# A change to a kernel

A Trainium2 kernel in raw Bass. Each change is traced through the code before it is run; then its result is given, and at the end why.

## The inputs

From the reference program:

~~~python
D_MODEL = 1024
BATCH = 1
SEQ = 256
DEPTH = 2
GLA_HEADS = 4
GLA_DK = 64
GLA_DV = 128
GLA_KEY = GLA_HEADS * GLA_DK
GLA_VAL = GLA_HEADS * GLA_DV
GATE_RANK = 16
GATE_NORMALIZER = 16.0
CHUNK = 64
CONV_CH = 512
CONV_WIDTH = 31
MIX_WIDTH = GLA_VAL + CONV_CH
IN_COLS = 2 * GLA_KEY + 2 * GLA_VAL + GATE_RANK + 2 * CONV_CH
D_FF = 2816
N_EXPERTS = 8
TOP_K = 2
N_DENSE = (DEPTH + 1) // 2
N_MOE = DEPTH // 2
EPS = 1e-6
kernel_name = "hybrid_gla_conformer_moe_trunk"
_drawn_inputs = setup_inputs
def setup_inputs(seed: int = 0) -> dict:
    key = jax.random.key(seed)
    ks = jax.random.split(key, 24)
    f32 = jnp.float32
    nrm = lambda k, s, sc: jax.random.normal(k, s, f32) * sc
    D = D_MODEL
    return {
        "x": jax.random.normal(ks[0], (BATCH, SEQ, D), f32),
        "ln1_w": 1.0 + nrm(ks[1], (DEPTH, D), 0.02),
        "w_in": nrm(ks[2], (DEPTH, D, IN_COLS), D ** -0.5),
        "w_gate_up": nrm(ks[3], (DEPTH, GATE_RANK, GLA_KEY), GATE_RANK ** -0.5),
        "b_gate": nrm(ks[4], (DEPTH, GLA_KEY), 0.1),
        "gla_norm_w": 1.0 + nrm(ks[5], (DEPTH, GLA_DV), 0.02),
        "conv_w": nrm(ks[6], (DEPTH, CONV_WIDTH, CONV_CH), CONV_WIDTH ** -0.5),
        "conv_b": nrm(ks[7], (DEPTH, CONV_CH), 0.02),
        "cn_w": 1.0 + nrm(ks[8], (DEPTH, CONV_CH), 0.02),
        "cn_b": nrm(ks[9], (DEPTH, CONV_CH), 0.02),
        "w_out": nrm(ks[10], (DEPTH, MIX_WIDTH, D), MIX_WIDTH ** -0.5),
        "ln2_w": 1.0 + nrm(ks[11], (DEPTH, D), 0.02),
        "wd_gate": nrm(ks[12], (N_DENSE, D, D_FF), D ** -0.5),
        "wd_up": nrm(ks[13], (N_DENSE, D, D_FF), D ** -0.5),
        "wd_down": nrm(ks[14], (N_DENSE, D_FF, D), D_FF ** -0.5),
        "w_router": nrm(ks[15], (N_MOE, D, N_EXPERTS), D ** -0.5),
        "we_gate": nrm(ks[16], (N_MOE, N_EXPERTS, D, D_FF), D ** -0.5),
        "we_up": nrm(ks[17], (N_MOE, N_EXPERTS, D, D_FF), D ** -0.5),
        "we_down": nrm(ks[18], (N_MOE, N_EXPERTS, D_FF, D), D_FF ** -0.5),
        "final_norm_w": 1.0 + nrm(ks[19], (D,), 0.02),
    }
def setup_inputs(seed=0):
    import zlib
    import numpy as np
    out = dict(_drawn_inputs(seed))
    spreads = {}
    factors = {}
    for name, (base, spread) in spreads.items():
        noise = np.random.default_rng([zlib.crc32(name.encode()), seed]).standard_normal(out[name].shape)
        drawn = base * np.exp(spread * noise) if base else spread * noise
        out[name] = __import__('jax').numpy.asarray(drawn.astype(out[name].dtype))
    for name, factor in factors.items():
        out[name] = (out[name] * factor).astype(out[name].dtype)
    return out
~~~

## The kernel

This version passes the check below. Parts that the changes do not touch are left out, as marked.

~~~python
from contextlib import ExitStack
import concourse.bass as bass
from concourse import mybir
F32 = mybir.dt.float32
F32R = mybir.dt.float32r
I32 = mybir.dt.int32
U8 = mybir.dt.uint8
ALU = mybir.AluOpType
ACT = mybir.ActivationFunctionType
AX = mybir.AxisListType.X
P = 128
UNIT = 2048
# ... lines 13 to 17 left out
def trunk(nc, x, ln1_w, w_in, w_gate_up, b_gate, gla_norm_w, conv_w, conv_b, cn_w, cn_b, w_out,
          ln2_w, wd_gate, wd_up, wd_down, w_router, we_gate, we_up, we_down, final_norm_w, out):
    _, T, D = x.shape
# ... lines 21 to 26 left out
    DK = KEY // HEADS
    FF = wd_gate.shape[2]
    NE = w_router.shape[2]
    TT, KD, CT, KT = T // P, D // P, CH // P, KEY // P
    HALF = D // 2
# ... lines 32 to 49 left out
    def used(n):
        for l in range(L):
            if BASE[l] <= n < BASE[l] + N_IN:
                return BASE[l] + DONE[l].index(ORDER[l][n - BASE[l]]) + 1
        return n + 1
# ... lines 55 to 64 left out
    at = {what: u for u, what in enumerate(plan)}
    LAST_UNITS = [at["gate", EC - 1, 0], at["up", EC - 1, 0]]
# ... lines 67 to 77 left out
    with ctx:
        def sem(name):
            return ctx.enter_context(nc.semaphore(name))
        def on(stack):
            return lambda name, shape, dt=F32: stack.enter_context(nc.sbuf_tensor(name, shape, dt))
# ... lines 83 to 118 left out
        s0 = ExitStack()
        sc = on(s0)
        sc("beside_h", [P, TT, D])
        tap_rows = sc("tap_rows", [P, L, P])
        pv_rows = sc("pv_rows", [P, P])
        gr_raw = sc("gr_raw", [P, L, KD, RANK])
        rt_raw = sc("rt_raw", [P, KD, NE])
        sc("beside_cu", [P, 2880])
        mask_f = sc("mask_f", [P, 8, P])
        s0.close()
        s1 = ExitStack()
        h = on(s1)("h", [P, TT, D])
        s1.close()
        s2 = ExitStack()
        sm = on(s2)
        qk = sm("qk", [P, 2, KT, T])
        o_sq = qk[:].rearrange("p a k t -> p (a k t)")
        qkE = [sm("qkE", [P, 2, KT, T])[:], lnw[:].rearrange("p (a k t) -> p a k t", a=2, k=KT)]
        og = qkE[0].rearrange("p a k t -> p (a k t)")
        Difs = sm("Difs", [P, 2, KT, T])
        cum = sm("cum", [P, KT, T])
        att = sm("att", [P, 2, 2 * TT, P])
        attx = sm("attx", [P, 2, 2, P])
        v = sm("v", [P, TT, VAL])
        PAD = TAPS - 1
        cu = sm("cu", [P, CT, PAD + T])
        c_sq = cu[:].rearrange("p c t -> p (c t)")[:, 0:CT * T]
        acc = sm("acc", [P, CT, T])
        c_rms = cum[:, 0, :]
        gr_t = Difs[0:RANK, 1, 0, :]
        cgate = acc[:, 2:4, :]
        diag = sm("diag", [P, DIAGS, P])
        o_ss = sm("o_ss", [P, TT * HEADS])
        xT = [Difs[:].rearrange("p a k t -> p (a k t)"), att[:].rearrange("p r a i -> p (r a i)")]
        s2.close()
        s3 = ExitStack()
        sd = on(s3)
        dg = sd("dg", [P, 512])
        dact = sd("dact", [P, 512])
        dT_hi = sd("dT_hi", [P, 2, 2, T], F32R)
        dT_lo = sd("dT_lo", [P, 2, 2, T], F32R)
        s3.close()
        s4 = ExitStack()
        se = on(s4)
        se("beside_h4", [P, TT, D])
        xg = se("xg", [P, D])
        xs_hi, y_hi = (t_hi[:].rearrange("p a b -> p (a b)")[:, D * k:D * (k + 1)] for k in range(2))
        xs_lo, y_lo = (t_lo[:].rearrange("p a b -> p (a b)")[:, D * k:D * (k + 1)] for k in range(2))
        xs_hi, xs_lo = (a.rearrange("p (k j) -> p k j", j=P) for a in (xs_hi, xs_lo))
        eg = se("eg", [P, 512])
        eact = se("eact", [P, 512])
        eT_hi = se("eT_hi", [P, 4, P], F32R)
        eT_lo = se("eT_lo", [P, 4, P], F32R)
        sel = se("sel", [P, TT, P])
        selT = se("selT", [P, T], F32R)
        cur = se("cur", [P, TT])
        mark = se("mark", [P, TT, 3])
        slot_gate = se("slot_gate", [P, 1])
        picked = se("picked", [P, 3])
        rows_at = se("rows_at", [P, 1], I32)
        token_row = se("token_row", [P, T])
        started = se("started", [P, 3])
        rout = se("rout", [P, 24, TT, NE])
        before = se("before", [P, P])
        slot_no = se("slot_no", [P, P])
        s4.close()
        YB = ctx.enter_context(nc.psum_tensor("YB", [P, 4, 512], F32))
        WBS = ctx.enter_context(nc.psum_tensor("WBS", [P, 4, 512], F32))
        WB = [WBS[:, i, :] for i in range(4)]
        last_up_ready = [sem(f"last_up_ready{i}") for i in range(2)]
        raw_ready = [sem(f"raw_ready{i}") for i in range(RAW)]
        x_ready = [sem(f"x_ready{t}") for t in range(TT)]
        first_lnw_ready, first_lnw_turned, first_lnw_columns, first_lnw_spread = (sem(s) for s in (
            "first_lnw_ready", "first_lnw_turned", "first_lnw_columns", "first_lnw_spread"))
        rows_ready, lnw_ready = sem("rows_ready"), sem("lnw_ready")
        gr_ready, small_ready = sem("gr_ready"), sem("small_ready")
        hi_ready, lo_ready, unit_used = sem("hi_ready"), sem("lo_ready"), sem("unit_used")
        first_half_hi, first_half_lo = sem("first_half_hi"), sem("first_half_lo")
        pool_step, consts_ready, turned_rows, params_ready = sem("pool_step"), sem("consts_ready"), sem("turned_rows"), sem("params_ready")
        small_hi, small_lo, router_ready = sem("small_hi"), sem("small_lo"), sem("router_ready")
# ... lines 199 to 204 stand in the diff
        cgate_ready, cu_ready, pads_ready = (sem(s) for s in ("cgate_ready", "cu_ready", "pads_ready"))
        diag_ready, diag_used = sem("diag_ready"), sem("diag_used")
        conv_step = [sem(f"conv_step{c}") for c in range(2)]
        pairs_ready, batch_ready, conv_done, conv_placed, conv_added = (sem(s) for s in (
            "pairs_ready", "batch_ready", "conv_done", "conv_placed", "conv_added"))
        gate_abs, gate_exp, gate_ln, gate_min, gate_sub, cum_ready = (sem(s) for s in ("gate_abs", "gate_exp", "gate_ln", "gate_min", "gate_sub", "cum_ready"))
        qk_ready, v_ready = sem("qk_ready"), sem("v_ready")
        dif_ready, decay_ready, qkE_ready, level_done, level_read = (sem(s) for s in (
            "dif_ready", "decay_ready", "qkE_ready", "level_done", "level_read"))
        coarse_read = sem("coarse_read")
        o_done, o_squared, o_summed, o_rooted, o_inverted, og_ready, o_gated, o_turned, mix_hi, mix_lo = (sem(s) for s in (
            "o_done", "o_squared", "o_summed", "o_rooted", "o_inverted", "og_ready", "o_gated", "o_turned", "mix_hi", "mix_lo"))
        c_summed, c_centred, c_squared, c_varied, c_rooted, c_inverted, c_scaled, c_silu, c_hi, c_lo = (sem(s) for s in (
            "c_summed", "c_centred", "c_squared", "c_varied", "c_rooted", "c_inverted", "c_scaled", "c_silu", "c_hi", "c_lo"))
        dgate_ready, dact_ready, dT_hi_ready, dT_lo_ready = (sem(s) for s in ("dgate_ready", "dact_ready", "dT_hi_ready", "dT_lo_ready"))
        counts_done, xs_half_ready, xs_lo_half_ready = sem("counts_done"), sem("xs_half_ready"), sem("xs_lo_half_ready")
        y_half_done, end_hi, end_lo, end_scaled, end_root = (sem(s) for s in ("y_half_done", "end_hi", "end_lo", "end_scaled", "end_root"))
        d_turned = sem("d_turned")
        logits_done, route_step, lead_exp, choice_ready, places_done, meta_ready, lead_ready = (sem(s) for s in (
            "logits_done", "route_step", "lead_exp", "choice_ready", "places_done", "meta_ready", "lead_ready"))
        cur_ready, sel_ready, gathered, xs_hi_ready, xs_lo_ready = (sem(s) for s in (
            "cur_ready", "sel_ready", "gathered", "xs_hi_ready", "xs_lo_ready"))
        picked_ready = sem("picked_ready")
        egate_ready, eact_ready, eT_done, eT_hi_ready, eT_lo_ready = (sem(s) for s in (
            "egate_ready", "eact_ready", "eT_done", "eT_hi_ready", "eT_lo_ready"))
        y_hi_ready, y_lo_ready, scattered, quad_added, selT_done, selT_ready = (sem(s) for s in (
            "y_hi_ready", "y_lo_ready", "scattered", "quad_added", "selT_done", "selT_ready"))
        out_stored = sem("out_stored")
        h_stored, rows_ready_at, xg_ready, xg_turned = sem("h_stored"), sem("rows_ready_at"), sem("xg_ready"), sem("xg_turned")
        rows_taken = sem("rows_taken")
        h_rows = nc.dram_tensor("h_rows", [T, D], F32, kind="Internal").ap()
        y_rows = nc.dram_tensor("y_rows", [1 + 2 * T, D], F32, kind="Internal").ap()
        STORED = NE - 1
        SUM_AT = [14, 16, 17, 18, 24, 26, 28, 29]
        TABLES_AT = [14, 16, 17, 18, 20]
        zeros_stored, y_stored, y_loaded, y_summed, dest_ready = (sem(s) for s in (
            "zeros_stored", "y_stored", "y_loaded", "y_summed", "dest_ready"))
        block = ctx.enter_context(nc.Block())
        LEVELS = [P, 64, 32, 16, 8, 4, 2, 1, 0]
        COARSE, FINE = 4, 5
        COARSE_READS = [2, 4, 8, 16]
        PV_BG, PV_CB, PV_CW, PV_CBB, PV_GN = 0, KT, KT + CT, KT + 2 * CT, KT + 3 * CT
        DVE_CONV = [(c, w) for w in range(TAPS) for c in (0, 1)]
        APART = 16
        PAIRS = TAPS - (APART - 1)
        PE_CONV = [(c, w) for c in (3, 2) for w in range(APART - 1, TAPS)]
        BY_SCALAR, BATCH = PAIRS, PAIRS // 2
        IN_BANK = {"V0": 0, "V1": 3, "CA0": 1, "CB0": 2, "CA1": 1, "CB1": 2, "G0": 0, "G1": 1}
        SUM_BANK, SQUARE_BANK = [0, 1], [2, 3]
        TURN_BANKS = [[0, 1, 2, 3], [0, 1, 1, 3], [0, 1, 1, 2], [0, 1, 2, 3]]
        def in_bank(name):
            return YB[:, 2 + "QK".index(name), :] if name in "QK" else WB[IN_BANK[name]]
        def turn_bank(j, q):
            return WB[TURN_BANKS[j][q]]
        def o_banks(k):
            return WBS[:, k:k + 2, :].rearrange("p a c -> p (a c)")
        def slot_use(n):
            return n % RAW, n // RAW + 1
        def ring(item):
            return RING if item is None or isinstance(item, int) else MOE_RING
        def tap_pairs(l):
            return gr_mem[:, 0, l, 0:4 * PAIRS].rearrange("p (b w c) -> p b w c", b=2, c=2)
        def ident64(l):
            return gr_mem[:, 1, l, 0:64]
        def pair_batch(n):
            return t_mem[:, n, HEADS * T:(HEADS + CT) * T].rearrange("p (w b j) -> p w b j", b=2, j=64)
        def hi_slot(n, item=None):
            return (n - MOE0 + (N_FF * item if isinstance(item, int) else 0)) % ring(item)
        wg_v = we_gate[0].rearrange("e (k p) f -> e p k f", p=P)
        wu_v = we_up[0].rearrange("e (k p) f -> e p k f", p=P)
        wd_v = we_down[0].rearrange("e (k p) n -> e p k n", p=P)
        @block.sync
        def _(sp):
            def small(l):
                sp.dma_start(tap_rows[0:TAPS * CT, l, :], conv_w[l].rearrange("w (c p) -> (w c) p", p=P)).then_inc(rows_ready, 16)
                for src, at0, k in ((b_gate, PV_BG, KT), (conv_b, PV_CB, CT), (cn_w, PV_CW, CT), (cn_b, PV_CBB, CT), (gla_norm_w, PV_GN, 1)):
                    r = l * NPV + at0
                    sp.dma_start(pv_rows[r:r + k, :], src[l].rearrange("(c p) -> c p", p=P)).then_inc(rows_ready, 16)
            for t in range(TT):
                sp.dma_start(X[:, t, :], x[0, P * t:P * (t + 1), :]).then_inc(x_ready[t], 16)
            def load(n, src, k):
                slot, _ = slot_use(n)
                if n >= RAW:
                    sp.wait_ge(unit_used, used(n - RAW))
# ... lines 289 to 315 left out
            def load_expert(e, item):
                for u, (what, c, part) in enumerate(plan):
                    slot, _ = slot_use(MOE0 + u)
                    sp.wait_ge(unit_used, item * N_FF + (MOE0 + u - RAW + 1))
                    if what == "down":
                        k0 = 4 * c + 2 * part
                        src, k = wd_v[e, :, k0:k0 + 2, :], 2
                    else:
                        w = wg_v if what == "gate" else wu_v
                        if u in LAST_UNITS:
                            ks = slice(4 * LAST_UNITS.index(u), 4 * LAST_UNITS.index(u) + 4)
# ... lines 327 to 332 left out
            sp.wait_ge(unit_used, used(MOE0 - RAW))
# ... lines 334 to 434 left out
        def _(act):
            def hi(n, item=None):
                slot, use = slot_use(n)
                if item is None:
                    act.wait_ge(raw_ready[slot], 16 * use)
                    if n >= RING:
                        act.wait_ge(unit_used, used(n - RING))
                else:
# ... lines 443 to 445 left out
                    act.wait_ge(unit_used, item * N_FF + (n - ring(item) + 1))
                act.activation(w_hi[:, hi_slot(n, item), :], raw[slot][:], ACT.Copy).then_inc(hi_ready, 1)
            preloads = []
            def preload(func):
                act.activation(idle[:, len(preloads):len(preloads) + 1], eps[:], func)
                preloads.append(func)
            def square(j, t, unread=None):
                act.activation(h[:, t, :] if unread is None else unread, X[:, t, :], ACT.Square, accum_out=ss[:, t:t + 1]).then_inc(squared, 1)
# ... lines 454 to 467 left out
            def after_unit(n):
                act.wait_ge(unit_used, used(n))
            def mixer(l):
# ... lines 471 to 483 left out
                def coarse(n):
# ... lines 485 to 488 left out
                    for r in range(2):
                        bank = YB[:, 2 * (n % 2) + r, :]
                        if n == 0:
                            act.activation(attx[:, r].rearrange("p a i -> p (a i)"), bank[:, 0:2 * P], ACT.Copy).then_inc(coarse_read, 1)
                            continue
                        for p0 in range(0, P, 2 * s):
                            act.activation(att[p0:p0 + s, r, :, p0 + s:p0 + 2 * s],
                                           bank.rearrange("p (a i) -> p a i", i=P)[p0:p0 + s, :, p0 + s:p0 + 2 * s],
# ... lines 497 to 583 left out
                for r in range(2):
                    rows = slice(64 * r, 64 * (r + 1))
                    for c in (2, 3):
                        act.activation(acc[rows, c, :], WB[2 + r][rows, T * (c - 2):T * (c - 1)], ACT.Identity,
                                       bias=pv[rows, l, PV_CB + c:PV_CB + c + 1]).then_inc(conv_placed, 1)
# ... lines 589 to 593 left out
                for t in range(TT):
                    tok = slice(P * t, P * (t + 1))
# ... lines 596 to 633 left out
            def dense_turn(c, n_free):
                if n_free is not None:
# ... lines 636 to 675 left out
            def expert(i, prev, stored=True):
                preload(ACT.Silu)
                for u in range(N_FF):
                    if u >= 2:
                        hi(MOE0 + u, i)
                    if u == 2 and prev is not None:
                        act.wait_ge(unit_used, i * N_FF + MOE0)
# ... lines 683 to 689 left out
                    if LAST_UP + 3 == u:
                        act.wait_ge(unit_used, i * N_FF + (MOE0 + LAST_UP + 1))
                        for g in range(2):
                            xs_half(g, i + 1)
                    for c in range(EC):
# ... lines 695 to 698 left out
                        if GATE_END[c] + LATER_BY[c] == u:
                            act.wait_ge(unit_used, i * N_FF + (MOE0 + GATE_END[c] + 1))
# ... lines 701 to 717 left out
            for half in range(2):
                if half:
                    act.wait_ge(unit_used, (last + 1) * N_FF + MOE0)
                else:
                    act.wait_ge(y_half_done, last + 1)
                act.activation(y_hi[:, HALF * half:HALF * (half + 1)], YB[:, half, :], ACT.Copy, scale=slot_gate[:]).then_inc(end_hi, 1)
# ... lines 724 to 729 left out
            act.activation(h[:, 1, HALF:], h[:, 1, HALF:], ACT.Copy, scale=rstd[:, 1:2]).then_inc(normed, 1)
        @block.vector
        def _(dve):
            def lo(n, item=None):
                slot, _ = slot_use(n)
                if item is None:
# ... lines 736 to 739 left out
            def normalize(j, t):
# ... lines 741 to 746 left out
                elif t == 0:
# ... lines 748 to 751 left out
            def turned(j, t):
                for g in range(2):
                    q = 2 * t + g
                    dst = (slice(None), slice(4 * g, 4 * g + 4), slice(P * t, P * (t + 1)))
# ... lines 756 to 770 left out
            def after_unit(n):
                dve.wait_ge(unit_used, used(n))
            def mixer(l):
# ... lines 774 to 779 left out
                def make_pairs():
                    low, high = tap_pairs(l)[0:64], tap_pairs(l)[64:P]
                    first, rest = taps[0:64, l], taps[64:P, l]
                    dve.memset(low[:, 1, 0, :], 0.0)
                    dve.memset(high[:, 0, 0, :], 0.0)
                    dve.tensor_copy(low[:, 0], first[:, APART - 1:TAPS, 2:4])
                    dve.tensor_copy(low[:, 1, 1:PAIRS], first[:, 0:PAIRS - 1, 2:4])
# ... lines 787 to 837 left out
                def level_read_out(n):
# ... lines 839 to 843 left out
                    bank = 2 * (n % 2)
                    dve.copy_predicated(att[:].rearrange("p r a i -> p (r a) i"), masks[:, n - 1:n, :].broadcast_to([P, 4 * TT, P]),
                                        YB[:, bank:bank + 2, :].rearrange("p r (a i) -> p (r a) i", i=P)).then_inc(level_read, 1)
                if l:
                    lo(b + 4)
# ... lines 849 to 861 left out
                if l == 0:
                    lo(b + 2)
                    lo(b + 3)
                    lo(b + 4)
                lo(b + 5)
# ... lines 867 to 885 left out
                lo(b + 6)
# ... lines 887 to 893 left out
                lo(b + 7)
                conv(18)
                lo(b + 8)
                decayed(2)
                differences(4)
                lo(b + 9)
# ... lines 900 to 903 left out
                lo(b + 10)
# ... lines 905 to 908 left out
                lo(b + 11)
# ... lines 910 to 923 left out
                lo(b + 12)
# ... lines 925 to 948 left out
                for r in range(2):
                    rows, others = slice(64 * r, 64 * (r + 1)), slice(64 * (1 - r), 64 * (2 - r))
                    dve.wait_ge(conv_placed, 4 * l + 2 * (r + 1))
                    part = acc[rows, 2:4, APART:T]
                    dve.tensor_tensor(part, part, WB[2 + r][others, :].rearrange("p (c t) -> p c t", c=2)[:, :, 0:T - APART],
                                      ALU.add).then_inc(conv_added, 1)
                lo(b + 13)
                for t in range(TT):
                    tok = slice(P * t, P * (t + 1))
# ... lines 958 to 960 left out
                lo(b + N_MIX)
                for t in range(TT):
                    tok = slice(P * t, P * (t + 1))
# ... lines 964 to 968 left out
                for t in range(TT):
                    tok = slice(P * t, P * (t + 1))
# ... lines 971 to 973 left out
                lo(b + N_MIX + 1)
# ... lines 975 to 979 left out
            for half, made, ready in ((0, first_half_hi, first_half_lo), (1, hi_ready, lo_ready)):
                part = slice(UNIT // 2 * half, UNIT // 2 * (half + 1))
# ... lines 982 to 987 left out
            lo(1)
# ... lines 989 to 991 left out
            lo(d0 + 2)
# ... lines 993 to 1005 left out
            for c in range(CHUNKS):
                while done < gate_at[c] + RING - d0:
                    lo(d0 + done)
                    done += 1
                if c == CHUNKS - 1:
                    lo(d0 + done)
# ... lines 1012 to 1014 left out
            while done < N_FF + 4:
                lo(d0 + done)
# ... lines 1017 to 1019 left out
            def x_turn(q):
                dve.wait_ge(x_turned, q + 1)
                dve.tensor_copy(xT[q // 2][:, HALF * (q % 2):HALF * (q % 2 + 1)], turn_bank(3, q)).then_inc(xT_ready, 1)
# ... lines 1023 to 1027 left out
            for half in range(2):
# ... lines 1029 to 1032 left out
                part = X[:, 1, HALF * half:HALF * (half + 1)]
# ... lines 1034 to 1042 left out
            eq, score, first, l2, second, comb, chosen, place, over, rank = (rout[:, k] for k in range(1, 11))
# ... lines 1044 to 1060 left out
            largest(lg, 0, first)
            step(dve.scalar_tensor_tensor(out=l2, in0=first, scalar=NEG, in1=lg, op0=ALU.mult, op1=ALU.add))
            largest(l2, 1, second)
            dve.tensor_tensor(chosen, first, second, ALU.add).then_inc(choice_ready, 1)
# ... lines 1065 to 1068 left out
            step(dve.scalar_tensor_tensor(out=place, in0=YB[:, 1, 0:TT * NE].rearrange("p (t e) -> p t e", t=TT), scalar=1.0,
                                          in1=chosen, op0=ALU.add, op1=ALU.mult))
            step(dve.tensor_scalar(place, place, -1.0, None, ALU.add))
            for t in range(TT):
                ins = dve.tensor_scalar(sel[:, t, :], slot_no[:], place[:, t, 0:1], None, ALU.is_equal)
# ... lines 1074 to 1080 left out
            step(dve.tensor_tensor(first, first, each(lead[:, :, 3:4]), ALU.mult))
            step(dve.tensor_tensor(second, second, each(lead[:, :, 4:5]), ALU.mult))
            step(dve.tensor_tensor(comb, first, second, ALU.add))
# ... lines 1084 to 1094 left out
            def take_picked(bank):
                dve.tensor_copy(picked[:], bank[:, 0:3]).then_inc(picked_ready, 1)
# ... lines 1097 to 1108 left out
            step(dve.tensor_copy(slot_of[:, 0:NE, :].rearrange("p e t -> p t e"), place))
# ... lines 1110 to 1114 left out
            def xs_part(count):
                for g, ready in enumerate((xs_half_ready, xs_hi_ready)):
                    half = slice(4 * g, 4 * g + 4)
# ... lines 1118 to 1120 left out
            def add_quad(r, count, bank):
                t, half = divmod(r, 2)
                dve.wait_ge(scattered, count)
                dve.wait_ge(quad_added, count)
                dst = X[:, t, HALF * half:HALF * (half + 1)]
                dve.tensor_tensor(dst, dst, bank, ALU.add).then_inc(quad_added, 1)
            for g, ready in enumerate((xs_half_ready, xs_hi_ready)):
                half = slice(4 * g, 4 * g + 4)
# ... lines 1129 to 1137 left out
            def sum_rows(piece):
                t, rank, half = piece // 4, piece // 2 % 2, piece % 2
                cs = slice(HALF * half, HALF * (half + 1))
# ... lines 1141 to 1148 left out
            def tables(part):
# ... lines 1150 to 1156 left out
                if part in (1, 2):
                    table, values = (slot_of, place) if part == 1 else (gate_of, comb)
# ... lines 1159 to 1170 left out
            def expert(i, prev, stored=True):
                for u in range(N_FF):
                    if u >= 2:
                        lo(MOE0 + u, i)
# ... lines 1175 to 1183 left out
                    for c in range(EC):
# ... lines 1185 to 1189 left out
                        if UP_END[c] + LATER_BY[c] == u:
                            dve.wait_ge(egate_ready, i * EC + (c + 1))
                            dve.wait_ge(unit_used, i * N_FF + (MOE0 + UP_END[c] + 1))
# ... lines 1193 to 1204 left out
            def next_two(i):
                for u in range(2):
                    lo(MOE0 + N_FF + u, i)
            for i in range(NE):
                if i == NE - 1:
                    dve.wait_ge(meta_ready, 1)
                    last = dve.value_load(meta[0:1, 0:1], min_val=NE - 1, max_val=ITEMS - 1)
                expert(i, i - 1 if i else None)
                if i < NE - 1:
                    next_two(i)
            with dve.If(last > NE - 1):
                with dve.Fori(NE - 1, last) as k:
                    next_two(k)
                    expert(k + 1, k, False)
            for half in range(2):
                cols = slice(HALF * half, HALF * (half + 1))
                dve.wait_ge(end_hi, half + 1)
                dve.scalar_tensor_tensor(out=y_lo[:, cols], in0=YB[:, half, :], scalar=slot_gate[:], in1=y_hi[:, cols].bitcast(F32),
                                         op0=ALU.mult, op1=ALU.subtract).then_inc(end_lo, 1)
            for n, r in enumerate((0, 1, 2, 3)):
                t, half = divmod(r, 2)
                dve.wait_ge(scattered, last * 4 + (n + 1 if n in (0, 3) else 3))
                dst = X[:, t, HALF * half:HALF * (half + 1)]
                dve.tensor_tensor(dst, dst, WB[r], ALU.add).then_inc(quad_added, 1)
            dve.wait_ge(quad_added, last * 4 + 5)
            dve.tensor_tensor(h[:, 1, HALF:], X[:, 1, HALF:], lnw[:, HALF:], ALU.mult).then_inc(end_scaled, 1)
            normalize(4, 0)
            dve.wait_ge(rooted, 5 * TT)
            dve.reciprocal(rstd[:, 1:2], rstd[:, 1:2]).then_inc(inverted, 1)
            dve.wait_ge(inverted, 5 * TT)
            dve.scalar_tensor_tensor(out=h[:, 1, 0:HALF], in0=X[:, 1, 0:HALF], scalar=rstd[:, 1:2], in1=lnw[:, 0:HALF],
                                     op0=ALU.mult, op1=ALU.mult).then_inc(normed, 1)
        @block.tensor
        def _(pe):
            def unit(n, item=None):
                if item is None:
                    pe.wait_ge(hi_ready, n + 1)
                    pe.wait_ge(lo_ready, n + 1)
                else:
                    pe.wait_ge(hi_ready, item * N_FF + (n + 1))
                    pe.wait_ge(lo_ready, item * N_FF + (n + 1))
                return w_hi[:, hi_slot(n, item), :], w_lo[n % RAW][:]
            def channels_unit(n, bank, between=None):
                hi, lo = (w.rearrange("p (k c) -> p k c", k=KD) for w in unit(n))
                for f in range(2):
                    dst = bank[:, T * f:T * (f + 1)]
                    if f and between is not None:
                        between()
                    for k in range(KD):
                        cols = slice(P * f, P * (f + 1))
                        pe.matmul(dst, lo[:, k, cols], t_hi[:, k, :], start=(k == 0), stop=False)
                        pe.matmul(dst, hi[:, k, cols], t_hi[:, k, :], start=False, stop=False)
                        ins = pe.matmul(dst, hi[:, k, cols], t_lo[:, k, :], start=False, stop=(k == KD - 1))
                ins.then_inc(unit_used, 1)
            def narrow(dst, small_hi_part, small_lo_part, j):
                for k in range(KD):
                    if k in (0, 4):
                        turned(j, 2 + k // 4)
                    pe.matmul(dst, small_lo_part[:, k, :], t_hi[:, k, :], start=(k == 0), stop=False)
                    pe.matmul(dst, small_hi_part[:, k, :], t_hi[:, k, :], start=False, stop=False)
                    ins = pe.matmul(dst, small_hi_part[:, k, :], t_lo[:, k, :], start=False, stop=(k == KD - 1))
                return ins
            def tokens_half(n, bank, t, j=None, within=None):
                if n == 0 and t == 0:
                    hi, lo = w_hi[:, hi_slot(0), :].rearrange("p (k c) -> p k c", k=KD), w_lo[0][:].rearrange("p (k c) -> p k c", k=KD)
                else:
                    hi, lo = (w.rearrange("p (k c) -> p k c", k=KD) for w in unit(n))
                dst = bank[:, 256 * t:256 * (t + 1)]
                for k in range(KD):
                    if n == 0 and t == 0 and k == 0:
                        pe.wait_ge(first_half_hi, 1)
                        pe.wait_ge(first_half_lo, 1)
                    if n == 0 and t == 0 and k == 4:
                        unit(n)
                    tok = slice(P * t, P * (t + 1))
                    if k == 5 and within is not None:
                        within()
                    if j is not None and k in (0, 4):
                        turned(j, 2 * t + k // 4)
                    pe.matmul(dst, t_hi[:, k, tok], hi[:, k, :], start=(k == 0), stop=False)
                    pe.matmul(dst, t_hi[:, k, tok], lo[:, k, :], start=False, stop=False)
                    ins = pe.matmul(dst, t_lo[:, k, tok], hi[:, k, :], start=False, stop=(k == KD - 1))
                if t == TT - 1:
                    ins.then_inc(unit_used, 1)
# ... lines 1289 to 1294 stand in the diff
                for k in range(2):
                    if k and between is not None:
                        between()
                    for a, w, s, e in ((a_hi, hi, True, False), (a_hi, lo, False, False), (a_lo, hi, False, True)):
                        for half in range(2):
                            ins = pe.matmul(YB[:, 2 * t + half, :], a[:, k0 + k, tok], w[:, k, HALF * half:HALF * (half + 1)],
                                            start=(first and k == 0 and s), stop=(last and k == 1 and e))
                if t == TT - 1:
                    ins.then_inc(unit_used, 1)
                elif last:
# ... lines 1305 to 1310 stand in the diff
                        if between is not None and (k, t) == (1, 0):
                            between()
                        if late is not None and (k, t) == (1, 1):
                            late()
                        for a, w, s in ((a_hi, hi, True), (a_hi, lo, False), (a_lo, hi, False)):
                            for half in range(2):
                                ins = pe.matmul(YB[:, 2 * t + half, :], a[:, k0 + k, tok], w[:, k, HALF * half:HALF * (half + 1)],
                                                start=(first and k == 0 and s), stop=False)
                ins.then_inc(unit_used, 1)
            def last_two(j, n, parts):
                for i, (a_hi, a_lo, k0) in enumerate(parts):
                    if j == 2:
                        pe.wait_ge(dT_hi_ready, CHUNKS - 1 + i)
                        pe.wait_ge(dT_lo_ready, CHUNKS - 1 + i)
                    elif i == 0:
                        pe.wait_ge(c_hi, TT * (j // 2) + 1)
                        pe.wait_ge(c_lo, TT * (j // 2) + 1)
                    down_half(n + i, a_hi, a_lo, k0, 0, last=(i == 1))
                if j != 2:
                    pe.wait_ge(c_hi, TT * (j // 2) + 2)
                    pe.wait_ge(c_lo, TT * (j // 2) + 2)
                if j == 3:
                    down_half(n, *parts[0], 1, between=lambda: turn_x(0, range(2)))
                    down_last(n + 1, *parts[1])
                    return
                for i, (a_hi, a_lo, k0) in enumerate(parts):
                    down_half(n + i, a_hi, a_lo, k0, 1, last=(i == 1), between=(lambda: turn_h(j, 0)) if i else None)
            def down_last(n, a_hi, a_lo, k0):
                hi, lo = (w.rearrange("p (k c) -> p k c", k=2) for w in unit(n))
                for half in range(2):
                    if half:
                        logits(0, 0)
                        logits(0, 1)
                    for k in range(2):
                        for a, w in ((a_hi, hi), (a_hi, lo), (a_lo, hi)):
                            ins = pe.matmul(YB[:, 2 + half, :], a[:, k0 + k, P:T], w[:, k, HALF * half:HALF * (half + 1)],
                                            start=False, stop=(k == 1 and a is a_lo))
                    ins.then_inc([half_done, unit_used][half], 1)
            def turn_x(t, halves):
                for g in halves:
                    if t and g == 0:
                        pe.wait_ge(half_added, 1)
                    else:
                        pe.wait_ge(added, 2 * TT + t + 1)
                    for k in range(4):
                        c0 = P * (4 * g + k)
                        ins = pe.transpose(turn_bank(3, 2 * t + g)[:, P * k:P * (k + 1)], X[:, t, c0:c0 + P], ident[:])
                    ins.then_inc(x_turned, 1)
            def logits(t, g):
                if (t, g) == (0, 0):
                    pe.wait_ge(router_ready, 1)
                pe.wait_ge(xT_ready, 2 * t + g + 1)
                for k in range(4 * g, 4 * g + 4):
                    ins = pe.matmul(YB[:, 0, NE * t:NE * (t + 1)], xT[t][:, P * k:P * (k + 1)], rt[:, k, :],
                                    start=(k == 0), stop=(k == KD - 1))
                return ins
            def turn_h(j, t):
                pe.wait_ge(normed, TT * j + t + 1)
                for g in range(2):
                    q = 2 * t + g
                    if q == 2 and j:
                        pe.wait_ge(t_lo_ready, 4 * j + 2)
                    for k in range(4):
                        ins = pe.transpose(turn_bank(j, q)[:, P * k:P * (k + 1)], h[:, t, P * (4 * g + k):P * (4 * g + k + 1)], ident[:])
                    ins.then_inc(h_turned, 1)
            def turned(j, q):
                pe.wait_ge(t_hi_ready, 4 * j + q + 1)
                pe.wait_ge(t_lo_ready, 4 * j + q + 1)
            def mixer(l):
                b = BASE[l]
                def gate_logits():
                    pe.wait_ge(gr_copied, l + 1)
                    for k in range(KT):
                        ins = pe.matmul(YB[:, 1, T * k:T * (k + 1)], wgu[:, l, P * k:P * (k + 1)], gr_t, start=True, stop=True)
                    ins.then_inc(logit_done, 1)
                def channels(name, **more):
                    channels_unit(number_of(l, name), in_bank(name), **more)
                def tokens(name):
                    tokens_unit(number_of(l, name), in_bank(name))
                def tokens_tile(name, t, j=None, within=None):
                    tokens_half(number_of(l, name), in_bank(name), t, j, within)
                done = [0]
                def conv(count):
                    for c, w in PE_CONV[done[0]:done[0] + count]:
# ... lines 1395 to 1402 left out
                        for r in range(2):
                            rows = slice(64 * r, 64 * (r + 1))
                            ins = pe.matmul(WB[2 + r][:, T * (c - 2):T * (c - 1)], both[rows, :], cu[rows, c, w:w + T],
# ... lines 1406 to 1408 left out
                        elif n == len(PE_CONV) - 1:
                            ins.then_inc(conv_done, 1)
                        done[0] += 1
                def level(n):
# ... lines 1413 to 1419 left out
                    elif n >= 2:
                        pe.wait_ge(level_read, FINE * l + n - 1 - COARSE)
                    if n == 0:
                        pairs = [(hp, hp, slice(0, P), slice(P, T)) for hp in range(2)]
                    else:
                        pairs = [(2 * t + hp, hp, slice(P * t, P * (t + 1)), slice(P * t, P * (t + 1))) for t in range(TT) for hp in range(2)]
                    for place, hp, js, is_ in pairs:
                        for r in range(2):
                            rows = slice(DK * r, DK * (r + 1))
                            bank = YB[:, 2 * (n % 2) + r, :]
                            ins = pe.matmul(bank[:, P * place:P * (place + 1)], src[rows, 0, hp, js], src[rows, 1, hp, is_],
# ... lines 1431 to 1459 left out
                channels("CA0", between=gate_logits)
# ... lines 1461 to 1496 left out
                for hd in range(HEADS):
                    hp, r = divmod(hd, 2)
                    vs = slice(DV * hd, DV * (hd + 1))
# ... lines 1500 to 1524 left out
                down_unit(b + N_IN, t_hi, t_lo, 0, True, between=lambda: channel_sums([0, 1]), late=lambda: channel_sums([2, 3]))
# ... lines 1526 to 1586 left out
            def gather(g, bank):
                for k in range(4):
                    cs = slice(P * (4 * g + k), P * (4 * g + k + 1))
                    for t in range(TT):
                        ins = pe.matmul(bank[:, P * k:P * (k + 1)], h[:, t, cs], sel[:, t, :], start=(t == 0), stop=(t == TT - 1))
                ins.then_inc(gathered, 1)
            def scatter(r, bank):
                t, half = divmod(r, 2)
                cs = slice(HALF * half, HALF * (half + 1))
                tok = slice(P * t, P * (t + 1))
                pe.matmul(bank, selT[:, tok], y_hi[:, cs], start=True, stop=False)
                pe.matmul(bank, selT[:, tok], y_lo[:, cs], start=False, stop=True).then_inc(scattered, 1)
            def pick(bank):
                for t in range(TT):
                    ins = pe.matmul(bank[:, 0:3], sel[:, t, :], mark[:, t, :], start=(t == 0), stop=(t == TT - 1))
# ... lines 1602 to 1607 left out
            def expert(i, prev, stored=True):
                for u, (what, c, part) in enumerate(plan):
# ... lines 1610 to 1612 left out
                    hi, lo = unit(MOE0 + u, i)
                    if what != "down":
                        k0 = 4 * (LAST_UNITS.index(u) if u in LAST_UNITS else part)
                        hi, lo = (w.rearrange("p (k c) -> p k c", k=4) for w in (hi, lo))
                        bank = WB[(0 if what == "gate" or u in LAST_UNITS else 2) + c % 2]
                        for k in range(4):
                            start, stop = k0 + k == 0, k0 + k == KD - 1
                            pe.matmul(bank, xs_hi[:, k0 + k, :], hi[:, k, :], start=start, stop=False)
                            pe.matmul(bank, xs_hi[:, k0 + k, :], lo[:, k, :], start=False, stop=False)
                            ins = pe.matmul(bank, xs_lo[:, k0 + k, :], hi[:, k, :], start=False, stop=stop)
                    else:
# ... lines 1624 to 1626 left out
                        hi, lo = (w.rearrange("p (k c) -> p k c", k=2) for w in (hi, lo))
                        if u == N_FF - 1:
                            for half in range(2):
                                for k in range(2):
                                    for a, w in ((eT_hi, hi), (eT_hi, lo), (eT_lo, hi)):
                                        ins = pe.matmul(YB[:, half, :], a[:, k, :], w[:, k, HALF * half:HALF * (half + 1)],
                                                        start=False, stop=(k == 1 and a is eT_lo))
                                if half == 0:
                                    ins.then_inc(y_half_done, 1)
                        for k in range(2 if u < N_FF - 1 else 0):
                            f = 2 * part + k
                            first, last = c == 0 and f == 0, False
                            for a, w, s, e in ((eT_hi, hi, True, False), (eT_hi, lo, False, False), (eT_lo, hi, False, True)):
                                for half in range(2):
                                    ins = pe.matmul(YB[:, half, :], a[:, f, :], w[:, k, HALF * half:HALF * (half + 1)],
                                                    start=(first and s), stop=(last and e))
                    ins.then_inc(unit_used, 1)
# ... lines 1644 to 1684 left out
def kernel(**inputs):
# ... lines 1686 to 1690 left out
    for name in _INS:
        a = np.ascontiguousarray(inputs[name])
        arrays[f"in_{name}"] = a
        args.append(nc.dram_tensor(f"in_{name}", a.shape, mybir.dt.from_np(a.dtype), kind="ExternalInput").ap())
# ... lines 1695 to 1698 left out
~~~

## The check

Each version is built for the chip and then run in the instruction-level simulator with its race detector on. The run must end, and the outputs must be finite and agree with the reference within bounds. A version can fail by a data race, a semaphore race, a deadlock, NaN or inf, wrong values, a read of memory that it has not written, or a refusal by the build. The simulator fills memory that was never written with NaN and refuses most reads of bytes that still belong to an earlier tile.

## Change 1, to the kernel above

~~~diff
--- before.py
+++ after.py
@@ -199,6 +199,7 @@
         squared, rooted, inverted, normed = sem("squared"), sem("rooted"), sem("inverted"), sem("normed")
         h_turned, t_hi_ready, t_lo_ready = sem("h_turned"), sem("t_hi_ready"), sem("t_lo_ready")
         tile_done = sem("tile_done")
+        place_left = sem("place_left")
         added = sem("added")
         half_done, half_added, x_turned, xT_ready = sem("half_done"), sem("half_added"), sem("x_turned"), sem("xT_ready")
         gr_done, gr_copied, logit_done = (sem(s) for s in ("gr_done", "gr_copied", "logit_done"))
@@ -1289,6 +1290,24 @@
             def tokens_unit(n, bank):
                 for t in range(TT):
                     tokens_half(n, bank, t)
+            by_rows = []
+            def down_by_rows(n, hi, lo, a_hi, a_lo, k0, first):
+                for step in range(2 * TT):
+                    if step >= 2:
+                        pe.wait_ge(place_left, 7 * len(by_rows) + 2 * (step - 1))
+                    elif step == 0 and by_rows:
+                        pe.wait_ge(unit_used, used(by_rows[-1]))
+                    for k in range(2):
+                        for a, w, s, e in ((a_hi, hi, True, False), (a_hi, lo, False, False), (a_lo, hi, False, True)):
+                            for r in range(2):
+                                rows = slice(64 * r, 64 * (r + 1))
+                                t, half = divmod((step + 2 * r) % (2 * TT), 2)
+                                ins = pe.matmul(YB[:, 2 * t + half, :], a[rows, k0 + k, P * t:P * (t + 1)],
+                                                w[rows, k, HALF * half:HALF * (half + 1)],
+                                                start=(first and step < 2 and k == 0 and s), stop=False)
+                                if k == 1 and e:
+                                    ins.then_inc(unit_used if step == 3 and r else place_left, 1)
+                by_rows.append(n)
             def down_half(n, a_hi, a_lo, k0, t, first=False, last=False, between=None):
                 hi, lo = (w.rearrange("p (k c) -> p k c", k=2) for w in unit(n))
                 tok = slice(P * t, P * (t + 1))
@@ -1305,6 +1324,9 @@
                     ins.then_inc(tile_done, 1)
             def down_unit(n, a_hi, a_lo, k0, first, between=None, late=None):
                 hi, lo = (w.rearrange("p (k c) -> p k c", k=2) for w in unit(n))
+                if between is None and late is None:
+                    down_by_rows(n, hi, lo, a_hi, a_lo, k0, first)
+                    return
                 for k in range(2):
                     for t in range(TT):
                         tok = slice(P * t, P * (t + 1))
~~~

### Trace

1. The diff, hunk by hunk.
- Hunk 1 adds the semaphore `place_left`.
- Hunk 2 adds the list `by_rows` and `down_by_rows`: matmuls over 64-partition halves of `a` and `w` into `YB` banks 0 to 3, waits on `place_left` and `unit_used`, increments of both.
- Hunk 3 sends each `down_unit` call without `between` and `late` to `down_by_rows`.

2. Shapes. T = 256 gives TT = 2; D = 1024 gives HALF = 512. `a[rows, k0 + k, P * t:P * (t + 1)]` is 64 × 128, `w[rows, k, HALF * half:HALF * (half + 1)]` is 64 × 512, the output `YB[:, 2 * t + half, :]` is 128 × 512 fp32, one bank. Both operands start at partition 0 for r = 0 and 64 for r = 1. The Trainium skill, "TensorE: Matmul & The Clock Gate", states that the row tile follows the operands' start partition at 0, 32, 64 or 96, so both positions are legal. The bytes read are those the old loop read whole, after the same `unit(n)`.

3. Banks. `divmod((step + 2 * r) % 4, 2)` makes the bank (step + 2r) mod 4.
- step 0: r0 bank 0, r1 bank 2
- step 1: r0 bank 1, r1 bank 3
- step 2: r0 bank 2, r1 bank 0
- step 3: r0 bank 3, r1 bank 1

Each bank receives both row halves, both k and all three products, so the contraction is complete.

4. Start flags. `start=(first and step < 2 and k == 0 and s)` is true once per bank: banks 0 and 2 in step 0, banks 1 and 3 in step 1, each on the first matmul into it. Steps 2 and 3 only accumulate. No start lands on a bank holding a partial sum of the same group. Only the order of summation changes.

5. Counts. `if k == 1 and e` fires twice per step, 8 times per call; (step 3, r 1) goes to `unit_used`, the other 7 to `place_left`. That matches `7 * len(by_rows)`. `unit_used` still gains one per unit, on the last matmul.

6. Different row tiles into one bank, inside a call. The Trainium skill, "PSUM — Partial Sum Buffer", states that different row tiles may not access one bank at the same time, that software must synchronize them, and that matmuls start and complete in program order. Start order alone does not keep two row tiles apart, since they run concurrently.
- First call, step 2 waits `place_left` ≥ 2: both step 0 tails (banks 0, 2) are complete. Step 2 reuses banks 2 and 0.
- Step 3 waits ≥ 4: step 1 is complete, banks 1 and 3 are free.
- Second call: waits 9 and 11 over a base of 7. A middle call, with 5 calls before it: base 35, waits 37 and 41 − 2 = 39. The last call m follows 7m + 2 and 7m + 4.
All increments come from PE matmuls completing in order, so each value names one instruction. Does an unwaited step overlap a same-bank step? Step 1 against 0, and step 3 against 2, use banks of the other parity. Closed by `pe.wait_ge(place_left, ...)`.

7. Between two calls. Step 0 waits `unit_used` ≥ `used(by_rows[-1])`, which for units outside the input ranges is n + 1: the increment on the last matmul of the previous call. Step 0 then puts r0 on bank 0, last written by r1 in step 2, and step 1 puts r0 on bank 1, last written by r1 in step 3. Both writers precede that increment, and the wait holds every later matmul. PE waits only on its own earlier increment, so no cycle forms. Where the previous call lies far back, the wait is met already and says nothing about the instructions just before.

8. Entry from full-array matmuls. The printed mixer call is `down_unit(b + N_IN, t_hi, t_lo, 0, True, between=..., late=...)`; it keeps the old loop, whose last six matmuls (k = 1, t = 1) write banks 2 and 3 with 128 rows. The calls after it are in the left-out lines 1526 to 1586. `last_two` takes two units with `start` false, and MIX_WIDTH 1024 is 4 units of 256 rows, so one unit, b + N_IN + 1, lies between. If it has no hooks it enters `down_by_rows`. In layer 0 `by_rows` is empty and step 0 has no wait: its second matmul writes bank 2 from rows 64 to 127, two instructions after the full matmul into bank 2. Is that two row tiles on one bank at once? The full matmul occupies all row groups, including the ones the new matmul uses, and the tensor page grants overlap of a weight load only where row groups differ; the measured collision concerns row tiles of one tiling mode. The Trainium skill does not say what a 128-row matmul followed by a 64-row one into the same bank requires. The printed lines show no disjoint pair here.

9. Exit to full-array matmuls. After step 3 (r0 bank 3, r1 bank 1) comes `last_two`, whose `down_half(..., t = 0)` writes banks 0 and 1 over 128 rows: bank 0 first, bank 1 second, directly behind r1's last write to bank 1. Its waits are on `c_hi` and `c_lo`, or on `dT_hi_ready` and `dT_lo_ready`, plus `unit(n)`. `hi_ready` for unit n rests on `used(n - RING)`, which does not cover unit n − 1. As in step 8, the follower shares array rows with the earlier writer of the bank, so the two are not disjoint tiles, and PSUM writes land in issue order.

10. Readers on other engines. Banks 0 and 1 are released by `tile_done` in `last_two`, later than every new matmul. The first write to bank 2 now comes second instead of seventh in a `first` unit. The guards against earlier readers of `YB` stand before the `down_unit` call or in left-out lines; the old loop header, lines 1305 to 1310, is printed in the diff and shows `for k`, `for t`, `tok` and no wait, so the early `return` drops none. The hook calls are dropped only when both are None.

11. Semaphores and loops. One more is added to 145; of the 256 on the core some are reserved. `down_unit` uses `unit(n)` without an item, so it is outside the expert's dynamic loop and the Python count `len(by_rows)` equals the executed count. The dense layer has 11 down units, so `place_left` stays below 7 × 11 = 77.

12. Weighing. Values, start flags and counts are right on every schedule. The riskiest new access inside the change is the swap of row halves on one bank, closed by `pe.wait_ge(place_left, 7 * len(by_rows) + 2 * (step - 1))` and across calls by `pe.wait_ge(unit_used, used(by_rows[-1]))`. The open risk is the unwaited boundary between 128-row and 64-row matmuls on one bank (steps 8 and 9), which would show as a bank conflict if the detector treats them as different tiles. No certain fault was found; the forecast is a pass, with a data race as the main alternative.

Verdict before the run: it passes the check (chance of passing: 57 in 100).

### Result

The version passed the check. It also gave the right result on a Trainium2 chip.

## Why change 1 passed

A near version failed with a data race:

~~~text
PsumBankConflict: PSUM bank conflict (core 0): PE WRITE(YB) and the earlier PE WRITE(YB) both use PSUM bank 2, partitions 0-31, and nothing orders them: the earlier instruction is PE instruction #751 and engine PE is only synchronized with PE instructions through #725. PSUM collision: two Tensor Engine matmuls from different row tiles (stationary operands at SBUF partitions 64 and 0, tiling mode 64x128) write the same PSUM bank quadrant (partitions 0-127 and 0-127) without ordering. The PE array runs different row tiles of one tiling mode concurrently; on trn2 this is NRT error 1004 (PSUM_COLLISION) at 4 or more fp32 columns per matmul and silently wrong sums at 1-2 columns.
[cut]
~~~

From that version to this one:

~~~diff
--- before.py
+++ after.py
@@ -200,4 +200,5 @@
         h_turned, t_hi_ready, t_lo_ready = sem("h_turned"), sem("t_hi_ready"), sem("t_lo_ready")
         tile_done = sem("tile_done")
+        place_left = sem("place_left")
         added = sem("added")
         half_done, half_added, x_turned, xT_ready = sem("half_done"), sem("half_added"), sem("x_turned"), sem("xT_ready")
@@ -1290,4 +1291,22 @@
                 for t in range(TT):
                     tokens_half(n, bank, t)
+            by_rows = []
+            def down_by_rows(n, hi, lo, a_hi, a_lo, k0, first):
+                for step in range(2 * TT):
+                    if step >= 2:
+                        pe.wait_ge(place_left, 7 * len(by_rows) + 2 * (step - 1))
+                    elif step == 0 and by_rows:
+                        pe.wait_ge(unit_used, used(by_rows[-1]))
+                    for k in range(2):
+                        for a, w, s, e in ((a_hi, hi, True, False), (a_hi, lo, False, False), (a_lo, hi, False, True)):
+                            for r in range(2):
+                                rows = slice(64 * r, 64 * (r + 1))
+                                t, half = divmod((step + 2 * r) % (2 * TT), 2)
+                                ins = pe.matmul(YB[:, 2 * t + half, :], a[rows, k0 + k, P * t:P * (t + 1)],
+                                                w[rows, k, HALF * half:HALF * (half + 1)],
+                                                start=(first and step < 2 and k == 0 and s), stop=False)
+                                if k == 1 and e:
+                                    ins.then_inc(unit_used if step == 3 and r else place_left, 1)
+                by_rows.append(n)
             def down_half(n, a_hi, a_lo, k0, t, first=False, last=False, between=None):
                 hi, lo = (w.rearrange("p (k c) -> p k c", k=2) for w in unit(n))
@@ -1307,14 +1326,5 @@
                 hi, lo = (w.rearrange("p (k c) -> p k c", k=2) for w in unit(n))
                 if between is None and late is None:
-                    for place in range(2 * TT):
-                        for k in range(2):
-                            for a, w, s in ((a_hi, hi, True), (a_hi, lo, False), (a_lo, hi, False)):
-                                for r in range(2):
-                                    rows = slice(64 * r, 64 * (r + 1))
-                                    bank = (place + 2 * r) % (2 * TT)
-                                    t, half = divmod(bank, 2)
-                                    ins = pe.matmul(YB[:, bank, :], a[rows, k0 + k, P * t:P * (t + 1)], w[rows, k, HALF * half:HALF * (half + 1)],
-                                                    start=(first and place < 2 and k == 0 and s), stop=False)
-                    ins.then_inc(unit_used, 1)
+                    down_by_rows(n, hi, lo, a_hi, a_lo, k0, first)
                     return
                 for k in range(2):
~~~

The change splits each matmul into row tiles at partitions 0 and 64 and rotates banks by `(step + 2 * r) % (2 * TT)`. Bank 2 is written from partition 64 in step 0 and from partition 0 in step 2. The deciding rule is in the message and in the Trainium skill, "PSUM — Partial Sum Buffer": different row tiles may not write one bank at once, and software must synchronize them. The message narrows it to row tiles of one tiling mode.

The near version has the same banks and start flags but no wait in its `place` loop. Its message names bank 2, stationary operands at partitions 64 and 0, and mode 64x128. The pair is likely #751, r = 1 of place 0, against r = 0 of place 2.

Here `pe.wait_ge(place_left, 7 * len(by_rows) + 2 * (step - 1))` holds step 2 until 2 increments, the last matmuls of step 0 into banks 0 and 2, and step 3 until 4. Each call adds 7. Across calls `pe.wait_ge(unit_used, used(by_rows[-1]))` waits on the last matmul of step 3; removing only that wait is not run. The unguarded boundary with 128-row matmuls raised no conflict in the simulator, and the chip run gave the right result.

The trace in hindsight. Step 6 decided it: banks 2 and 0 swap row tiles in step 2, behind the `place_left` wait, and the near version's message confirms that hazard. Two false steps. Step 8 puts the first row-tile matmul into bank 2 "two instructions after the full matmul into bank 2"; the full matmul into bank 3 and the r = 0 matmul into bank 0, among others, stand between, which changes no conclusion. Step 11 says "`place_left` stays below 7 × 11 = 77", but `by_rows` is one list for every hook-free `down_unit` call, in the mixers of both layers as in the dense part, so the dense count of 11 alone gives no bound; the calls are left out and the total cannot be formed. Steps 8, 9 and 10 rested partly on left-out call sites. The doubt of steps 8 and 9, the 128-row to 64-row boundary on one bank, is settled for the check.

To carry over. When a matmul is split into row tiles that take turns on PSUM banks, list bank against start partition for every step and across calls, and check that a wait that implies the earlier matmul's completion, or an explicit drain, stands wherever a bank quadrant passes from one row tile to another of the same tiling mode.
